# A change to a kernel

A Trainium2 kernel in Tile. Each change is traced through the code before it is run; then its result is given, and at the end why.

## The inputs

From the reference program:

~~~python
D_MODEL = 1024
BATCH = 1
SEQ = 2048
DEPTH = 1
CHUNK = 64
D_MIX = D_MODEL
D_ATT = D_MIX // 2
N_ATT_HEADS = 8
ATT_HEAD_DIM = D_ATT // N_ATT_HEADS
LEFT_CHUNKS = 8
BAND = (LEFT_CHUNKS + 1) * CHUNK
REL_CLIP = 128
D_GLA_V = D_MIX - D_ATT
N_GLA_HEADS = 4
D_GLA_K = D_GLA_V // 2
GLA_HEAD_K = D_GLA_K // N_GLA_HEADS
GLA_HEAD_V = D_GLA_V // N_GLA_HEADS
GLA_LOW_RANK = 16
GLA_TAU = 16.0
D_PLE = 256
LN_EPS = 1e-5
RMS_EPS = 1e-6
DEEPNORM_ALPHA = (2.0 * DEPTH) ** 0.25
DEEPNORM_BETA = (8.0 * DEPTH) ** -0.25
D_IN_PROJ = 4 * D_ATT + 2 * D_GLA_K + 2 * D_GLA_V + GLA_LOW_RANK
kernel_name = "hymba_chunked_attn_gla_deepnorm"
_first_inputs = setup_inputs
_narrow_inputs = setup_inputs
~~~

The reference program's inputs, by name, type and shape:

~~~text
x: float32 [1, 2048, 1024]
p: float32 [1, 1, 2048, 256]
ln_in_g: float32 [1024]
ln_in_b: float32 [1024]
w_in: float32 [1, 1024, 3600]
w_gla_gate: float32 [1, 16, 256]
b_gla_gate: float32 [1, 256]
rel_bias: float32 [1, 8, 257]
gla_norm_g: float32 [1, 4, 128]
w_out: float32 [1, 1024, 1024]
w_ple: float32 [1, 256, 1024]
w_ple_gate: float32 [1, 1024, 1024]
b_ple_gate: float32 [1, 1024]
ln_g: float32 [1, 1024]
ln_b: float32 [1, 1024]
~~~

## The kernel

This version passes the check below. Parts that the changes do not touch are left out, as marked.

~~~python
import heapq
from contextlib import ExitStack
import numpy as np
import concourse.bacc as bacc
import concourse.bass as bass
import concourse.tile as tile
from concourse import mybir
from concourse._compat import with_exitstack
from concourse.bass_utils import run_bass_kernel_spmd
import concourse._compat as _compat
def _quiet(msg, *args, **kwargs):
    kwargs.pop("level", None)
_compat.warn_once_per_call_stack = _quiet
_compat.log.warn_once_per_call_stack = _quiet
try:
    bass.log.warn_once_per_call_stack = _quiet
except Exception:
    pass
F32 = mybir.dt.float32
F32R = mybir.dt.float32r
I32 = mybir.dt.int32
AF = mybir.ActivationFunctionType
OP = mybir.AluOpType
AX = mybir.AxisListType
NEG = -1e30
ALPHA = 2.0 ** 0.25
NU = 61
DELAY = 1
LN_EPS = 1e-5
RMS_EPS = 1e-6
TAU_INV = 1.0 / 16.0
QSCALE = 0.125
@with_exitstack
def hymba_layer_kernel(
    ctx: ExitStack,
    tc: tile.TileContext,
    x: bass.AP,
    p: bass.AP,
    wi: bass.AP,
    wv: bass.AP,
    wo: bass.AP,
    wpg: bass.AP,
    wple: bass.AP,
    vec: bass.AP,
    lnrow: bass.AP,
    relr: bass.AP,
    wgate: bass.AP,
    out: bass.AP,
):
    nc = tc.nc
    seq = x.shape[0]
    NSB = seq // 1024
    base = ctx.enter_context(tc.tile_pool(name="base", bufs=1))
    pool_w = ctx.enter_context(tc.tile_pool(name="pool_w", bufs=8))
    pool_r = ctx.enter_context(tc.tile_pool(name="pool_r", bufs=2))
    pool_u = ctx.enter_context(tc.tile_pool(name="pool_u", bufs=NU))
    pool_p = ctx.enter_context(tc.tile_pool(name="pool_p", bufs=5))
    pool_t = ctx.enter_context(tc.tile_pool(name="pool_t", bufs=4))
    small = ctx.enter_context(tc.tile_pool(name="small", bufs=4))
    dram = ctx.enter_context(tc.tile_pool(name="dram", bufs=1, space=bass.MemoryType.DRAM))
    pproj = ctx.enter_context(tc.tile_pool(name="pproj", bufs=2, space=bass.MemoryType.PSUM))
    ptp = ctx.enter_context(tc.tile_pool(name="ptp", bufs=1, space=bass.MemoryType.PSUM))
    def U(name, dt=F32):
        return pool_u.tile([128, 512], dt, name=name, tag="u")
    clock = {"t": 0, "n": 0}
    pend = []
    lazy = []
    sides = []
    def defer(n, fn, heap=pend):
        clock["n"] += 1
        heapq.heappush(heap, (clock["t"] + n, clock["n"], fn))
    def run_pend(limit, heap=pend):
        while heap and heap[0][0] <= limit:
            heapq.heappop(heap)[2]()
    def step(sd):
        try:
            w = next(sd["gen"])
            sd["due"] += (1 if w is None else w) * sd["scale"]
            sd["done"] += 1
            if sd["done"] == sd["limit"]:
                sd["over"] = True
        except StopIteration:
            sd["over"] = True
    def tick():
        clock["t"] += 1
        run_pend(clock["t"])
        run_pend(clock["t"], lazy)
        for sd in list(sides):
            while not sd["over"] and sd["due"] <= clock["t"]:
                step(sd)
    def set_side(gen, scale=1.0, delay=0.0, limit=None, carry=False):
        sides.append({"gen": gen, "scale": scale, "due": clock["t"] + 1 + delay, "done": 0,
                      "limit": limit, "over": False, "carry": carry})
    def end_sides(every=False):
        for sd in list(sides):
            while not sd["over"] and (every or not sd["carry"]):
                step(sd)
        sides[:] = [sd for sd in sides if not sd["over"]]
    def end_pend():
        run_pend(1 << 60)
    hT_hi = [[None, None] for _ in range(8)]
    hT_lo = [[None, None] for _ in range(8)]
    mix = [[None, None] for _ in range(8)]
    ident = base.tile([128, 128], F32, name="ident")
    anti = base.tile([128, 128], F32, name="anti")
    jp = U("jp", I32)[:, 0:128]
    nc.gpsimd.iota(jp, pattern=[[1, 128]], base=0, channel_multiplier=-1)
    nc.gpsimd.tensor_scalar(ident, jp, 0.0, None, op0=OP.is_equal)
    nc.vector.tensor_scalar(anti, jp, 0.0, None, op0=OP.is_lt)
    nc.vector.memset(anti[64:128, 0:64], 0.0)
    vecs = base.tile([128, 30], F32, name="vecs")
    nc.sync.dma_start(vecs, vec)
    lng, lnb = vecs[:, 0:8], vecs[:, 8:16]
    gnorm, bgate = vecs[:, 24:28], vecs[:, 28:30]
    hbpg = base.tile([128, 8], F32, name="hbpg")
    nc.vector.tensor_scalar(hbpg, vecs[:, 16:24], 0.5, None, op0=OP.mult)
    nhalf = base.tile([128, 8], F32, name="nhalf")
    nc.vector.memset(nhalf, -0.5)
    state = [[base.tile([128, 128], F32, name=f"st{s}_{i}") for i in range(2)] for s in range(2)]
    for s in range(2):
        nc.vector.memset(state[s][0], 0.0)
    wgt = base.tile([128, 256], F32R, name="wgt")
    def copy_split(src, hi, lo, lo_eng):
        nc.vector.tensor_copy(hi, src)
        lo_eng.tensor_tensor(lo, src, hi.bitcast(F32), op=OP.subtract)
    def rstd_of(var, eps, n):
        v1 = small.tile([128, 4], F32, name="v1")
        nc.vector.tensor_scalar(v1[:, :n], var, eps, None, op0=OP.add)
        r = small.tile([128, 4], F32, name="rstd")
        nc.gpsimd.tensor_tensor(r[:, :n], v1[:, :n], nhalf[:, :n], op=OP.pow)
        return r
    def x_load(sb, g, blocks=range(4)):
        xs = []
        for b in blocks:
            t0 = sb * 1024 + g * 512 + b * 128
            xs.append([U("x"), U("x")])
            for hf in range(2):
                nc.sync.dma_start(xs[-1][hf], x[t0:t0 + 128, hf * 512:(hf + 1) * 512])
        return xs
    def pair_stat(sts):
        mv = small.tile([128, 2, 2], F32, name="bmv2")
        for b, st in enumerate(sts):
            nc.vector.bn_aggr(mv[:, b, :], st)
        return mv, rstd_of(mv[:, :len(sts), 1], LN_EPS, len(sts))
    def pair_nm(mv, r, n=2):
        nm = small.tile([128, 2], F32, name="nmr2")
        nc.vector.scalar_tensor_tensor(nm[:, :n], mv[:, :n, 0], -1.0, r[:, :n], op0=OP.mult, op1=OP.mult)
        return nm
    def x_stat(xs, blocks):
        sts = []
        for b in blocks:
            st = small.tile([128, 2, 6], F32, name="bst")
            for i, h in enumerate(xs[b]):
                nc.vector.bn_stats(st[:, i, :], h)
            sts.append(st)
            yield
        mr = pair_stat(sts)
        yield
        nm = pair_nm(*mr, len(sts))
        yield mr[1], nm
    def x_half(t, r, nm, b, eng):
        if eng is nc.scalar:
            nc.scalar.activation(t, t, AF.Identity, bias=nm[:, b:b + 1], scale=r[:, b:b + 1])
        else:
            eng.tensor_scalar(t, t, r[:, b:b + 1], nm[:, b:b + 1], op0=OP.mult, op1=OP.add)
    def x_norm(xs, on_act=False):
        for b in range(4):
            st = small.tile([128, 2, 6], F32, name="bst")
            for i, h in enumerate(xs[b]):
                nc.vector.bn_stats(st[:, i, :], h)
            mv = small.tile([128, 2], F32, name="bmv")
            nc.vector.bn_aggr(mv, st)
            r = rstd_of(mv[:, 1:2], LN_EPS, 1)
            yield
            if on_act:
                nm = small.tile([128, 1], F32, name="nmr")
                nc.vector.scalar_tensor_tensor(nm, mv[:, 0:1], -1.0, r[:, 0:1], op0=OP.mult, op1=OP.mult)
            for t in xs[b]:
                if on_act:
                    nc.scalar.activation(t, t, AF.Identity, bias=nm, scale=r[:, 0:1])
                else:
                    nc.vector.tensor_scalar(t, t, mv[:, 0:1], r[:, 0:1], op0=OP.subtract, op1=OP.mult)
            yield
    def ln_T(g, xs, pst, blocks=range(4)):
        c0 = blocks[0] * 128
        c = slice(c0, c0 + 128 * len(blocks))
        for k in range(8):
# ... lines 188 to 204 left out
    def w_cols(i):
        return order[i].shape[1] * order[i].shape[2]
    def w_tile(pool, dt, i, name, tag="w"):
        return pool.tile([128, 1088], dt, name=name, tag=tag)[:, 0:w_cols(i)].rearrange(
            "p (k c) -> p k c", c=order[i].shape[2])
    def w_flat(t):
        return t.rearrange("p k c -> p (k c)").bitcast(F32)
    def first_use(i):
        return keys.index(keys[i]) == i
    def w_load(i, pool=pool_r, tag="r"):
        if i >= len(order) or i in wt or not first_use(i):
            return
        wt[i] = w_tile(pool, F32, i, "wraw", tag)
        queued.append(nc.sync.dma_start(wt[i], order[i]).ins)
    def w_fetch(i):
        wt[i] = w_tile(pool_w, F32R, i, "whi"), w_tile(pool_w, F32R, i, "wlo")
        for n in range(2):
            nc.sync.dma_start(w_flat(wt[i][n]), kept[keys[i]][n])
    def w_keep(i):
        if keys.count(keys[i]) > 1:
            kept[keys[i]] = d = dram.tile([2, 128, w_cols(i)], F32, name="wkept%d" % i)
            for n in range(2):
                nc.sync.dma_start(d[n], w_flat(wt[i][n]))
    def w_split(i, part=None):
# ... lines 229 to 232 left out
        if not isinstance(wt[i], tuple):
# ... lines 234 to 237 left out
            else:
                nc.scalar.activation(hi, raw, AF.Copy)
            wt[i] = (raw, hi, None)
        if part in (None, "lo"):
# ... lines 242 to 246 left out
    def w_next(i):
        def rest():
            w_split(i)
            w_load(i + 2)
        w_split(i, "act")
        defer(2, rest, lazy)
    def w_done(i):
        del wt[i]
        defer(DELAY, lambda: w_next(i + 4), lazy)
    def gemm(i, ks, c0, rhs, evac, last, cols=slice(0, 512), ps=None, lo_last=False):
        w_split(i)
        hi, lo = wt[i]
        if ps is None:
            ps = pproj.tile([128, 512], F32, name="proj")
# ... lines 261 to 275 left out
    def h_rhs(g):
        return lambda k: (hT_hi[k][g], hT_lo[k][g])
    AQ, AK, AV, AG, GQ, GK, GV, GG = 0, 4, 8, 12, 16, 18, 20, 24
# ... lines 279 to 281 left out
    I = lambda *ns: [("i", n) for n in ns]
# ... lines 283 to 294 left out
    def take(n):
        c = cur[0]
        cur[0] += n
        return list(range(c, c + n))
    def load_rows():
        rows = []
        for i in range(2):
            for hf in range(2):
                t = pool_p.tile([128, 640], F32, name="rows", tag="p")
                nc.sync.dma_start(t[:, 0:512], bass.AP(
                    tensor=lnrow.tensor, offset=lnrow.offset + i * 1024 + hf * 512,
                    ap=[[0, 128], [1, 512]]))
                rows.append(t[:, 0:512])
        return rows
    def ln_store(sb, g, b, hf, y, rows, eng, mul=None):
        (mul or nc.vector).tensor_tensor(y, y, rows[hf], op=OP.mult)
        eng.tensor_tensor(y, y, rows[2 + hf], op=OP.add)
        ln_put(sb, g, b, hf, y)
    def ln_put(sb, g, b, hf, y):
        t0 = sb * 1024 + g * 512 + b * 128
        nc.sync.dma_start(out[t0:t0 + 128, hf * 512:(hf + 1) * 512], y)
    def ln_out(sb, g, rows, ys, pst):
        for b in range(4):
            st = small.tile([128, 2, 6], F32, name="bst")
# ... lines 319 to 327 left out
            mv = small.tile([128, 2], F32, name="bmv")
            nc.vector.bn_aggr(mv, st)
            nm = small.tile([128, 1], F32, name="nmu")
# ... lines 331 to 337 left out
            for hf in range(2):
                nc.vector.scalar_tensor_tensor(y[hf], y[hf], r[:, 0:1], rows[hf],
                                               op0=OP.mult, op1=OP.mult)
                nc.vector.tensor_tensor(y[hf], y[hf], rows[2 + hf], op=OP.add)
                ln_put(sb, g, b, hf, y[hf])
            yield
    def ln_last(sb, g, rows, ys, pst):
        st = [small.tile([128, 8, 6], F32, name="bst8") for _ in range(4)]
        y = [[U("ysb"), U("ysb")] for _ in range(4)]
        pss = {}
        def part(b, ks, ps):
            c = lambda k: slice(k % 4 * 128, k % 4 * 128 + 128)
            for k in ks:
                nc.tensor.transpose(ps[:, c(k)], ys[k][:, b * 128:(b + 1) * 128], ident)
            for k in ks:
                nc.vector.bn_stats(st[b][:, k, :], ps[:, c(k)])
        sc = {}
        def scale(b0):
            mv, r = pair_stat(st[b0:b0 + 2])
            nm = pair_nm(mv, r)
            for b in range(2):
                sc[b0 + b] = mv[:, b, 0:1], r[:, b:b + 1], nm[:, b:b + 1]
        def norm(b, hf):
            src = pss[b] if hf else y[b][0]
            nc.scalar.activation(y[b][hf], src, AF.Identity, bias=sc[b][2], scale=sc[b][1])
        def fin(b, hf, eng, mul=None):
            norm(b, hf)
            ln_store(sb, g, b, hf, y[b][hf], rows, eng, mul)
        for b in range(4):
            ps = pst(0)
            part(b, range(4), ps)
            nc.scalar.activation(y[b][0], ps, AF.Copy)
            yield 3
        yield 2
# ... lines 372 to 391 left out
        TT = lambda eng, b, hf, i, op: eng.tensor_tensor(y[b][hf], y[b][hf], rows[2 * i + hf], op=op)
        for b in range(2, 4):
            part(b, [6], pss[b])
        TT(nc.vector, 1, 1, 0, OP.mult)
        for b in range(2, 4):
            part(b, [7], pss[b])
        mv, r = pair_stat(st[2:])
        for b in range(2):
            nc.vector.scalar_tensor_tensor(y[2 + b][1], pss[2 + b], mv[:, b, 0:1], rows[1],
                                           op0=OP.subtract, op1=OP.mult)
        nm = pair_nm(mv, r)
        TT(nc.gpsimd, 1, 1, 1, OP.add)
        ln_put(sb, g, 1, 1, y[1][1])
        for b in (1, 0):
            nc.scalar.activation(y[2 + b][0], y[2 + b][0], AF.Identity, bias=nm[:, b:b + 1], scale=r[:, b:b + 1])
        for b in range(2):
            nc.vector.scalar_tensor_tensor(y[2 + b][1], y[2 + b][1], r[:, b:b + 1], rows[3],
                                           op0=OP.mult, op1=OP.add)
            ln_put(sb, g, 2 + b, 1, y[2 + b][1])
        TT(nc.gpsimd, 3, 0, 0, OP.mult)
        TT(nc.vector, 2, 0, 0, OP.mult)
        TT(nc.vector, 2, 0, 1, OP.add)
        ln_put(sb, g, 2, 0, y[2][0])
        TT(nc.vector, 3, 0, 1, OP.add)
        ln_put(sb, g, 3, 0, y[3][0])
    def silu_evac(ps, k, g, first):
        t = U("t")
        nc.scalar.activation(t, ps, AF.Tanh, scale=0.5)
        if first:
            mix[k][g] = U("mix")
            nc.vector.scalar_tensor_tensor(mix[k][g], t, 1.0, ps, op0=OP.add, op1=OP.mult)
        else:
            nc.vector.scalar_tensor_tensor(t, t, 1.0, ps, op0=OP.add, op1=OP.mult)
            nc.vector.scalar_tensor_tensor(mix[k][g], t, 0.5, mix[k][g], op0=OP.mult, op1=OP.mult)
    Fd = dram.tile([8, 64, 768], F32, name="relrows")
    khist = dram.tile([4, 2, 128, 512], F32, name="khist")
    vhist = dram.tile([2, 4, 2, 128, 512], F32, name="vhist")
    def rel_load():
        ext = pool_t.tile([128, 6, 256], F32, name="ext", tag="t").rearrange("p a b -> p (a b)")[0:8, 0:768]
        nc.sync.dma_start(ext[:, 511:767], relr[:, 0:256])
        return ext
    def rel_rows(ext):
        nc.vector.memset(ext[:, 767:768], 0.0)
        nc.vector.tensor_copy(ext[:, 0:511], ext[:, 511:512].to_broadcast([8, 511]))
        nc.scalar.dma_start(Fd, ext[:, None, :].to_broadcast([8, 64, 768]))
    def gla_phase(sb):
        es = ExitStack()
        gps = es.enter_context(tc.tile_pool(name="glaps", bufs=1, space=bass.MemoryType.PSUM))
        glrT = [U("glrT", F32R), U("glrT", F32R)]
        for t in glrT:
            nc.gpsimd.memset(t.bitcast(F32), 0.0)
        att = []
        ps_tp = lambda: ptp.tile([128, 512], F32, name="tp")
        ps_kv = lambda: gps.tile([128, 512], F32, name="kvp")
        ins = {}
        def ev_q(u):
            def ev(ps):
                ins[u, "q"] = U("gq")
                nc.scalar.activation(ins[u, "q"], ps, AF.Copy, scale=QSCALE)
            return ev
        def ev_k(u):
            def ev(ps):
                ins[u, "k"] = U("gk")
                nc.scalar.activation(ins[u, "k"], ps, AF.Copy)
            return ev
        def gemm_v(i, u, b0, lo_last=False, last=False):
            g = u % 2
            w_split(i)
            w_split(i + 1)
            nw = max(256, order[i].shape[2])
            W = [wt[i + n] if nw > 256 else [t.rearrange("p (k a) c -> p k (a c)", a=2) for t in wt[i + n]]
                 for n in range(2)]
            if b0 == 0:
                ins[u, "v"] = [U("gv").rearrange("p (b c) -> p b c", c=256) for _ in range(2)]
                if nw > 256:
                    ins[u, "g"] = U("glr")
            j = 0
            for b in (b0, b0 + 1):
                if nw > 256 or b == b0:
                    ps = pproj.tile([128, 512], F32, name="proj")
                c0 = 0 if nw > 256 else b % 2 * 256
                job = [[(k, hT_hi, 0), (k, hT_lo, 0), (k, hT_hi, 1)] for k in range(8)]
                if lo_last:
                    job = [x[:2] for x in job] + [x[2:] for x in job]
                job = sum(job, [])
                for n, (k, h, m) in enumerate(job):
                    nc.tensor.matmul(ps[:, c0:c0 + nw], lhsT=h[k][g][:, b * 128:(b + 1) * 128],
                                     rhs=W[k // 4][m][:, k % 4, :], start=(n == 0), stop=(n == 23))
                    j += 1
                    if j % 8 == 0:
                        tick()
                if nw > 256:
                    defer(1, lambda ps=ps, b=b: ev_vg(ps, u, b))
            if last:
                w_done(i)
                w_done(i + 1)
            if nw == 256:
                v = ins[u, "v"][b0 // 2].rearrange("p b c -> p (b c)")
                defer(1, lambda: nc.scalar.activation(v, ps, AF.Copy))
        def ev_vg(ps, u, b):
            v, gl = ins[u, "v"][b // 2][:, b % 2, :], ins[u, "g"]
            nc.scalar.activation(v, ps[:, 0:256], AF.Copy)
            nc.scalar.activation(gl[:, b * 16:b * 16 + 16], ps[:, 256:272], AF.Copy)
            if b == 3:
                defer(3, lambda: ev_g(u % 2, gl))
        def ev_g(g, gl):
            p2 = ps_tp()
            for b in range(4):
                nc.tensor.transpose(p2[0:16, b * 128:(b + 1) * 128], gl[:, b * 16:b * 16 + 16], ident)
            hl = glrT[g]
            nc.scalar.activation(hl[0:16, :], p2[0:16, :], AF.Copy)
            nc.scalar.activation(hl[64:80, :], p2[0:16, :], AF.Copy)
            nc.vector.tensor_tensor(hl[32:48, :], p2[0:16, :], hl[0:16, :].bitcast(F32), op=OP.subtract)
        half = [slice(0, 64), slice(64, 128)]
        gated = {}
        def gates(s, g):
            eL, en, L, kd = (U(n) for n in ("eL", "en", "L", "kd"))
            z = ps_tp()
            nc.tensor.matmul(z, lhsT=wgt[:, s * 128:(s + 1) * 128], rhs=glrT[g], start=True, stop=True)
            bg = bgate[:, s:s + 1]
            yield 1
            nc.scalar.activation(eL, z, AF.Abs, bias=bg)
            nc.scalar.activation(eL, eL, AF.Exp, scale=-1.0)
            nc.vector.tensor_scalar(en, z, bg, 0.0, op0=OP.add, op1=OP.min)
            yield 2
            nc.scalar.activation(eL, eL, AF.Ln, bias=1.0)
            yield 2.2
            nc.vector.tensor_tensor(en, en, eL, op=OP.subtract)
            nc.vector.tensor_tensor_scan(L, mask, en, 0.0, OP.mult, OP.add)
            yield 1.5
            nc.scalar.activation(eL, L, AF.Exp, scale=TAU_INV)
            nc.scalar.activation(en, L, AF.Exp, scale=-TAU_INV)
            Le = c42(L)[:, :, :, 63]
            W = small.tile([128, 4, 2], F32, name="W")
            nc.vector.tensor_tensor(W[:, :, 0], Le[:, :, 0], Le[:, :, 1], op=OP.add)
            nc.vector.tensor_copy(W[:, :, 1], Le[:, :, 1])
            dA = small.tile([128, 4, 2], F32, name="dA")
            yield 1.2
            kn = pool_t.tile([128, 6, 256], F32, name="kn", tag="t").rearrange(
                "p a b -> p (a b)")[:, 0:768].rearrange("p (b a t) -> p b a t", b=4, a=3)
            nc.vector.tensor_tensor(c42(kd), W[:, :, :, None].to_broadcast([128, 4, 2, 64]), c42(L),
                                    op=OP.subtract)
            nc.vector.tensor_tensor(kn[:, :, 1, :], Le[:, :, 0:1].to_broadcast([128, 4, 64]),
                                    c42(L)[:, :, 0, :], op=OP.subtract)
            nc.scalar.activation(dA[:, :, 0], W[:, :, 0], AF.Exp, scale=TAU_INV)
            nc.scalar.activation(dA[:, :, 1], Le[:, :, 0], AF.Exp, scale=TAU_INV)
            yield 1.5
            nc.scalar.activation(kd, kd, AF.Exp, scale=TAU_INV)
            nc.scalar.activation(kn[:, :, 1, :], kn[:, :, 1, :], AF.Exp, scale=TAU_INV)
            gated[s, g] = eL, en, kd, kn, dA
        def c42(t):
            return t.rearrange("p (b c t) -> p b c t", c=2, t=64)
        def unit(s, g, before):
            yield from before
            u = 2 * s + g
            q, k = ins.pop((u, "q")), ins.pop((u, "k"))
            v = ins.pop((u, "v"))
            eL, en, kd, kn, dA = gated.pop((s, g))
            qf, kf, qp, qn = (U(n) for n in ("qf", "kf", "qp", "qn"))
            nc.vector.tensor_tensor(kd, kd, k, op=OP.mult)
            nc.vector.tensor_tensor(qf, q, eL, op=OP.mult)
            yield 2
            nc.vector.tensor_tensor(kn[:, :, 0:3:2, :], c42(k), c42(en), op=OP.mult)
            nc.vector.tensor_tensor(kn[:, :, 1, :], kn[:, :, 1, :], c42(k)[:, :, 0, :], op=OP.mult)
            p2 = ps_kv()
            for b in range(4):
                nc.tensor.transpose(p2[:, b * 128:(b + 1) * 128], kd[:, b * 128:(b + 1) * 128], ident)
            kdT = U("kdT")
            nc.scalar.activation(kdT, p2, AF.Copy)
            yield 1.5
            nc.vector.tensor_tensor(qn, q, en, op=OP.mult)
            nc.vector.tensor_tensor(kf, k, eL, op=OP.mult)
            yield 1
            kv = ps_kv()
            for b in range(4):
                for h, r in enumerate(half):
                    nc.tensor.matmul(kv[r, b * 128:(b + 1) * 128],
                                     lhsT=kdT[:, b * 128 + 64 * h:b * 128 + 64 * h + 64],
                                     rhs=v[b // 2][:, b % 2, h * 128:(h + 1) * 128], start=True, stop=True)
            kvs = U("kvs")
            nc.scalar.activation(kvs, kv, AF.Copy)
            sts = fixed("sts").rearrange("p (b d) -> p b d", d=128)
            st = [state[s][g], sts[:, 0, :], sts[:, 1, :], sts[:, 2, :], state[s][1 - g]]
            nc.vector.tensor_copy(c42(qp)[:, :, 0, :], c42(qf)[:, :, 0, :])
            nc.vector.tensor_tensor(c42(qp)[:, :, 1, :], c42(qf)[:, :, 1, :],
                                    dA[:, :, 1:2].to_broadcast([128, 4, 64]), op=OP.mult)
            for b in range(4):
                nc.vector.scalar_tensor_tensor(st[b + 1], st[b], dA[:, b, 0:1], kvs[:, b * 128:(b + 1) * 128],
                                               op0=OP.mult, op1=OP.add)
            yield 2
            C = [gps.tile([128, 4, 128], F32, name=f"CN{h}") for h in range(2)]
            N = [gps.tile([128, 4, 128], F32, name=f"O{h}")[:, :, 0:64] for h in range(2)]
            for b in range(4):
                t0 = b * 128
                for c, o, t in ((0, 0, 0), (2, 1, 1), (1, 0, 1)):
                    for h, r in enumerate(half):
                        nc.tensor.matmul(C[h][half[o], b, t * 64:t * 64 + 64], lhsT=kn[r, b, c, :],
                                         rhs=qf[r, t0 + t * 64:t0 + t * 64 + 64], start=True, stop=True)
                for o in range(2):
                    t1 = slice(t0 + o * 64, t0 + o * 64 + 64)
                    for h, r in enumerate(half):
                        nc.tensor.matmul(N[h][half[o], b, :], lhsT=kf[r, t1], rhs=qn[r, t1],
                                         start=True, stop=True)
            for h in range(2):
                nc.scalar.activation(att[h][half[0]], C[h][half[0]], AF.Copy)
                nc.scalar.activation(att[h][half[1], :, 64:128], C[h][half[1], :, 64:128], AF.Copy)
            for h in range(2):
                for o, r in enumerate(half):
                    c = slice(64 * o, 64 * o + 64)
                    nc.vector.copy_predicated(att[h][r, :, c],
                                              anti.bitcast(I32)[r, None, c].to_broadcast([64, 4, 64]),
                                              N[h][r])
            yield 4
            O = [gps.tile([128, 4, 128], F32, name=f"O{h}") for h in range(2)]
            for b in range(4):
                for h, r in enumerate(half):
                    nc.tensor.matmul(O[h][:, b, :], lhsT=qp[r, b * 128:(b + 1) * 128], rhs=st[b][r, :],
                                     start=(b == 0), stop=False, skip_group_check=True)
            for b in range(4):
                for h in range(2):
                    nc.tensor.matmul(O[h][:, b, :], lhsT=att[h][:, b, :],
                                     rhs=v[b // 2][:, b % 2, h * 128:(h + 1) * 128],
                                     start=False, stop=True, skip_group_check=True)
            yield 1
            set_side(tail(s, g, O), carry=True)
        def tail(s, g, O):
            sq = [U(f"sq{h}").rearrange("p (b d) -> p b d", b=4) for h in range(2)]
            for h in range(2):
                nc.scalar.activation(sq[h], O[h], AF.Square)
            yield 2
            rs = []
            for h in range(2):
                ss = small.tile([128, 4], F32, name="ss")
                nc.vector.tensor_reduce(ss, sq[h], axis=AX.X, op=OP.add)
                nc.vector.tensor_scalar(ss, ss, 1.0 / 128.0, None, op0=OP.mult)
                rs.append(rstd_of(ss, RMS_EPS, 4))
            yield 4
            for h in range(2):
                nc.vector.tensor_tensor(sq[h], O[h], rs[h][:, :, None].to_broadcast([128, 4, 128]),
                                        op=OP.mult)
            yield 3
            for h in range(2):
                p2 = gps.tile([128, 4, 128], F32, name=f"O{h}").rearrange("p a b -> p (a b)")
                for b in range(4):
                    nc.tensor.transpose(p2[:, b * 128:(b + 1) * 128], sq[h][:, b, :], ident)
                mix[4 + 2 * s + h][g] = U("mix")
                nc.scalar.activation(mix[4 + 2 * s + h][g], p2, AF.Copy,
                                     scale=gnorm[:, 2 * s + h:2 * s + h + 1])
                yield 2
        a = take(4)
        b4 = take(4)
        gg = take(2)
        def four(idx, s, g):
            u = 2 * s + g
            for b0 in (0, 2):
                gemm_v(idx[0], u, b0, last=(g == 1 and b0 == 2))
            gemm(idx[2], 8, 0, h_rhs(g), ev_q(u), g == 1)
            gemm(idx[3], 8, 0, h_rhs(g), ev_k(u), g == 1)
        def head(idx):
            names = ("O0", "O1", "tp")
            n = [0]
            def bank():
                n[0] += 1
                m = names[n[0] % 3]
                return ps_tp() if m == "tp" else gps.tile([128, 4, 128], F32, name=m).rearrange(
                    "p a b -> p (a b)")
            pss = [gps.tile([128, 4, 128], F32, name=f"CN{i}").rearrange("p a b -> p (a b)")
                    for i in range(2)]
            lo, hi = slice(0, 256), slice(256, 512)
            E = mybir.EngineType
            xs = edge["x0"]
            def side():
                yield from ln_T(0, xs, bank, range(2, 4))
                for b0 in (0, 2):
                    for v in x_stat(edge["x"], (b0, b0 + 1)):
                        pass
                    yield
                    for b in range(2):
                        for hf in range(2):
                            x_half(edge["x"][b0 + b][hf], *v, b, nc.scalar)
                    yield
                wgr = gate.pop()
                for r in (0, 32, 64):
                    r = slice(r, r + 16)
                    nc.vector.tensor_copy(wgt[r, :], wgr[r, :])
                nc.vector.tensor_tensor(wgt[r, :], wgr[r, :], wgt[r, :].bitcast(F32), op=OP.subtract)
                rel_rows(edge.pop("ext"))
                for _ in ln_T(1, edge["x"], bank):
                    yield 2
            with tc.manual_schedule(engines={E.DVE, E.Activation, E.Pool}):
                st = [x_stat(xs, (b,)) for b in range(2)]
                for _ in range(2):
                    next(st[0])
                next(st[1])
                r, nm = next(st[0])
                next(st[1])
                x_half(xs[0][0], r, nm, 0, nc.scalar)
                x_half(xs[0][1], r, nm, 0, nc.vector)
                r, nm = next(st[1])
                x_half(xs[1][0], r, nm, 0, nc.scalar)
                x_half(xs[1][1], r, nm, 0, nc.vector)
                w_split(0, "dve")
                for k, _ in enumerate(ln_T(0, xs, bank, range(0, 2))):
                    if k == 1:
                        w_split(1, "act")
                w_split(0, "lo")
                w_split(1, "lo")
                w_split(2, "act")
                st = [x_stat(xs, (b,)) for b in (2, 3)]
                for _ in range(2):
                    next(st[0])
                next(st[1])
                v2 = next(st[0])
                x_half(xs[2][0], *v2, 0, nc.scalar)
                next(st[1])
                v = next(st[1])
                x_half(xs[3][0], *v, 0, nc.scalar)
                x_half(xs[2][1], *v2, 0, nc.vector)
                x_half(xs[3][1], *v, 0, nc.vector)
                w_split(2, "lo")
                w_split(3, "act")
                w_split(3, "lo")
                w_load(4)
                w_load(5)
                set_side(side(), delay=8, scale=0.9)
                gemm_v(idx[0], 0, 0, True)
                for m in (2, 3):
                    gemm(idx[m], 8, 0, h_rhs(0), None, False, lo, pss[m - 2], True)
                gemm_v(idx[0], 0, 2)
                for m in (2, 3):
                    gemm(idx[m], 8, 0, h_rhs(0), (ev_q, ev_k)[m - 2](0), False, hi, pss[m - 2])
                end_sides()
                end_pend()
        turn = [0]
        def ps_any():
            turn[0] += 1
            return gps.tile([128, 4, 128], F32, name=("CN0", "CN1", "O0", "O1")[turn[0] % 4]).rearrange(
                "p a b -> p (a b)")
        yield ps_any
        if sb:
            four(a, 0, 0)
        else:
            head(a)
        fixed = lambda name, dt=F32: pool_p.tile([128, 640], dt, name=name, tag="p")[:, 0:512]
        mask = fixed("smask")
        nc.gpsimd.memset(mask, 1.0)
        nc.gpsimd.memset(mask.rearrange("p (c t) -> p c t", t=64)[:, :, 0:1], 0.0)
        for h in range(2):
            t = fixed(f"att{h}")
            nc.gpsimd.memset(t, 0.0)
            att.append(t.rearrange("p (b t) -> p b t", b=4))
        end_sides()
        end_pend()
        set_side(unit(0, 0, gates(0, 0)))
        for idx, s, g in ((a, 0, 1), (b4, 1, 0), (b4, 1, 1)):
            early = gates(s, g)
            set_side(early, delay=14 if s else 21, carry=True)
            four(idx, s, g)
            end_sides()
            sides[:] = [sd_ for sd_ in sides if sd_["gen"] is not early]
            end_pend()
            set_side(unit(s, g, early))
        for n in range(2):
            for g in range(2):
# ... lines 756 to 759 left out
        def close():
            end_sides(True)
            es.close()
        edge["close"] = close
    def attn_phase(sb):
        es = ExitStack()
        aps = None
        Q = {}
        K = {}
        V = {}
        def ev_q(pr, g):
            def ev(ps):
                qh = [U("qh", F32R), U("qh", F32R)]
                ql = [U("ql", F32R), U("ql", F32R)]
                for h in range(2):
                    r = slice(64 * h, 64 * h + 64)
                    for d in (h, 1 - h):
                        o = slice(64 * d, 64 * d + 64)
                        nc.scalar.activation(qh[h][o, :], ps[r, :], AF.Copy, scale=QSCALE)
                    for d in (h, 1 - h):
                        o = slice(64 * d, 64 * d + 64)
# ... lines 781 to 785 left out
        def ev_k(pr, g):
            def ev(ps):
                for h in range(2):
                    K[pr, g, h] = t = U("k", F32R)
                    r = slice(64 * h, 64 * h + 64)
                    o = slice(64 - 64 * h, 128 - 64 * h)
                    nc.scalar.activation(t[r, :], ps[r, :], AF.Copy)
                    nc.vector.tensor_tensor(t[o, :], ps[r, :], t[r, :].bitcast(F32), op=OP.subtract)
                    if g == 1 and sb + 1 < NSB:
                        nc.sync.dma_start(khist[pr, h], t.bitcast(F32))
            return ev
        def gemm_v(i, pr, g, last):
            w_split(i)
            w_split(i + 1)
            W = [[t.rearrange("p (k a) c -> p k (a c)", a=2) for t in wt[i + n]] for n in range(2)]
            for bp in range(2):
                ps = pproj.tile([128, 512], F32, name="proj")
# ... lines 803 to 815 left out
        def ev_v(ps, pr, g, bp):
            p4 = ps.rearrange("p (b e c) -> p b e c", b=2, e=2)
            for e in range(2):
                if bp == 0:
                    V[pr + e, g] = U("v")
                t = V[pr + e, g]
                nc.scalar.activation(t.rearrange("p (b c) -> p b c", c=128)[:, 2 * bp:2 * bp + 2, :],
                                     p4[:, :, e], AF.Copy)
                if bp and (e or g and sb + 1 < NSB):
                    nc.sync.dma_start(vhist[sb % 2, pr + e, g], t)
        def v_load(pr, g):
            V[pr, g] = t = U("v")
            nc.sync.dma_start(t, vhist[(sb if g >= 0 else sb - 1) % 2, pr, g % 2])
        def hist(pr, h):
            if sb == 0:
                return
            K[pr, -1, h] = t = U("k", F32R)
            nc.sync.dma_start(t.bitcast(F32), khist[pr, h])
            if h == 0:
                v_load(pr, -1)
        bias = {}
        def load_bias(pr, h):
            f = Fd[:]
            bias[pr, h] = t = pool_p.tile([128, 640], F32, name="bias", tag="p")
            nc.gpsimd.memset(t[64:128, 0:64], NEG)
            nc.gpsimd.memset(t[0:64, 576:640], NEG)
            with tc.issue_after(queued[-1]):
                for r0 in (0, 64):
                    nc.sync.dma_start(t[r0:r0 + 64, r0:r0 + 576], bass.AP(
                        tensor=f.tensor, offset=f.offset + (2 * pr + h) * 64 * 768 + 127,
                        ap=[[767, 64], [1, 576]]))
        steps = [(pr, g, h, qp, a) for pr in range(4) for g in range(2) for qp in range(2)
                 for h in range(2) for a in range(2)]
        st = {}
# ... lines 850 to 852 left out
        def blk(n):
            pr, g, h, qp, a = steps[n]
            i = sb * 8 + g * 4 + 2 * qp + a
            return i, min(i, 4) + 1
        def S(n):
            pr, g, h, qp, a = steps[n]
            qh, ql = Q[pr, g]
            i, nkb = blk(n)
            j = 2 * qp + a
            ncol = nkb * 128
            ps = aps.tile([128, 1024], F32, name="S")
# ... lines 864 to 877 left out
            P = pool_p.tile([128, 640], F32, name="P", tag="p")
            s4 = small.tile([128, 4], F32, name="s4")
            nc.vector.tensor_tensor_reduce(P[:, :ncol], ps[:, 512 - n_prev:512 + n_cur],
                                           bias[pr, h][:, 640 - ncol:640], 1.0, -3e38,
                                           OP.add, OP.max, s4[:, 0:1])
            nc.vector.tensor_scalar(s4[:, 1:2], s4[:, 0:1], -1.0, None, op0=OP.mult)
            nc.scalar.activation(P[:, :ncol], P[:, :ncol], AF.Exp, bias=s4[:, 1:2], scale=1.0,
                                 accum_out=s4[:, 2:3])
            st[n] = (P, s4)
        def norm(n):
            ncol = blk(n)[1] * 128
            P, s4 = st[n]
            nc.vector.reciprocal(s4[:, 3:4], s4[:, 2:3])
            nc.gpsimd.tensor_scalar(P[:, :ncol], P[:, :ncol], s4[:, 3:4], 1.0,
                                    op0=OP.mult, op1=OP.mult)
        def T(n):
            a = steps[n][4]
            i, nkb = blk(n)
            P, _ = st.pop(n)
            if a == 0:
                pts[n // 2] = pool_t.tile([128, 6, 256], F32, name="PT", tag="t")
# ... lines 899 to 902 left out
            for b0 in range(0, nkb, 3):
                nb = min(3, nkb - b0)
                ps = aps.tile([128, 3, 128], F32, name="PT", bufs=2)
# ... lines 906 to 910 left out
                else:
                    nc.scalar.activation(pt[:, ks, cs], ps[:, :nb, :], AF.Copy)
        def PV(n):
            pr, g, _, qp, _ = steps[n]
            i, _ = blk(n - 1)
            pt = pts.pop(n // 2 - 1), pts.pop(n // 2)
            if qp == 0:
                pvs[pr, g] = aps.tile([128, 512], F32, name="PV")
# ... lines 919 to 921 left out
            for m, b in enumerate(ks):
# ... lines 923 to 925 left out
                for h in range(2):
                    r = slice(64 * h, 64 * h + 64)
                    nc.tensor.matmul(pv[r, qp * 256 + c0:qp * 256 + c1],
                                     lhsT=V[pr, gi][:, kb * 128 + 64 * h:kb * 128 + 64 * h + 64],
                                     rhs=pt[h][:, b - k0, c0:c1], start=(m == 0), stop=(m == len(ks) - 1))
            if qp == 1:
                nc.vector.scalar_tensor_tensor(mix[pr][g], pvs.pop((pr, g)), 0.5, mix[pr][g],
                                               op0=OP.mult, op1=OP.mult)
        def attn():
            N = len(steps)
            for n in range(N + 4):
                if 0 <= n - 1 < N:
                    norm(n - 1)
                if n < N:
                    pr, g, h, qp, a = steps[n]
                    if pr % 2 and n % 8 == 0:
                        v_load(pr, g)
                    if g == 1 and qp == 1 and a == 1 and pr < 3:
                        S(n)
                        load_bias(pr + 1, h)
# ... lines 946 to 955 left out
        def gate(i, pr, g):
            gemm(i, 8, 0, h_rhs(g), lambda ps: silu_evac(ps, pr, g, True), g == 1)
        for pr in range(4):
            odd = pr % 2
            idx = take(4)
            for g in range(2):
# ... lines 962 to 981 left out
                if aps is None:
                    edge.pop("close")()
                    aps = es.enter_context(tc.tile_pool(name="attnps", bufs=1, space=bass.MemoryType.PSUM))
# ... lines 985 to 997 left out
    def mix_split(g):
        for k in (4, 5, 0, 1, 2, 3, 6, 7):
            mh[k][g] = U("mh", F32R)
            if g == 1 and k < 4:
                ml[k][g] = pool_p.tile([128, 640], F32R, name="mlp", tag="p")[:, 0:512]
            else:
                ml[k][g] = U("ml", F32R)
            nc.scalar.activation(mh[k][g], mix[k][g], AF.Copy)
            nc.vector.tensor_tensor(ml[k][g], mix[k][g], mh[k][g].bitcast(F32), op=OP.subtract)
            yield
    edge = {}
    def out_phase(sb):
        es = ExitStack()
        ops = es.enter_context(tc.tile_pool(name="outps", bufs=1, space=bass.MemoryType.PSUM))
        ps_tq = lambda: ops.tile([128, 512], F32, name="tq", bufs=3)
# ... lines 1013 to 1015 left out
        def p_T(g):
            big = lambda name, dt: pool_t.tile([128, 6, 256], dt, name=name, tag="t")
# ... lines 1018 to 1024 left out
            for k in range(2):
# ... lines 1026 to 1029 left out
                c = slice(k * 512, (k + 1) * 512)
                nc.scalar.activation(h_[:, c], ps, AF.Copy)
                nc.vector.tensor_tensor(l_[:, c], ps, h_[:, c].bitcast(F32), op=OP.subtract)
                pT[k] = (h_[:, c], l_[:, c])
                yield
        def ev_r(s, g):
            def ev(ps):
                t = U("t")
                nc.vector.scalar_tensor_tensor(t, hT_hi[s][g].bitcast(F32), ALPHA, ps,
                                               op0=OP.mult, op1=OP.add)
                nc.vector.scalar_tensor_tensor(t, hT_lo[s][g].bitcast(F32), ALPHA, t,
                                               op0=OP.mult, op1=OP.add)
                nc.scalar.activation(hT_hi[s][g], t, AF.Copy)
                nc.vector.tensor_tensor(hT_lo[s][g], t, hT_hi[s][g].bitcast(F32), op=OP.subtract)
            return ev
        def ev_ple(s):
            def ev(ps):
                ple[s] = U("ple")
                nc.scalar.activation(ple[s], ps, AF.Copy)
            return ev
        def r_sum(s, g):
            y = ys[g][s] = U("y")
            nc.gpsimd.tensor_tensor(y, hT_hi[s][g].bitcast(F32), hT_lo[s][g].bitcast(F32), op=OP.add)
        def ev_y(s, g, cols=slice(0, 512)):
            def ev(ps):
                t = U("t")[:, cols]
                nc.scalar.activation(t, ps[:, cols], AF.Tanh, scale=0.5, bias=hbpg[:, s:s + 1])
                nc.vector.scalar_tensor_tensor(t, t, 1.0, ple[s][:, cols], op0=OP.add, op1=OP.mult)
                if ys[g][s] is not None:
                    y = ys[g][s][:, cols]
                    nc.vector.scalar_tensor_tensor(y, t, 0.5, y, op0=OP.mult, op1=OP.add)
                    return
                y = ys[g][s] = U("y")
                nc.vector.scalar_tensor_tensor(y, t, 0.5, hT_hi[s][g].bitcast(F32),
                                               op0=OP.mult, op1=OP.add)
                nc.vector.tensor_tensor(y, y, hT_lo[s][g].bitcast(F32), op=OP.add)
            return ev
        wos = take(8)
# ... lines 1068 to 1079 left out
        for g in range(2):
# ... lines 1081 to 1085 left out
                def side():
                    yield from p_T(1)
                    if nxt:
                        yield from x_norm(xs, True)
                set_side(side(), scale=3)
            else:
                rows = load_rows()
                def side():
                    if nxt:
                        yield from ln_T(0, xs, ps_tq)
                        edge["x"] = x_load(sb + 1, 1)
                    yield from ln_out(sb, 0, rows, ys[0], ps_tq)
                    if nxt:
                        yield from x_norm(edge["x"], True)
                set_side(side(), scale=1.0 if nxt else 1.1)
                if not nxt:
                    bank = lambda n: ptp.tile([128, 512], F32, name="tp") if n else ps_tq()
# ... lines 1103 to 1110 left out
            def half(hf, s):
                c = slice(hf * 256, hf * 256 + 256)
                gemm(idx[s], 8, 0, h_rhs(g), ev_y(s, g, c), hf == 1, c)
            E = mybir.EngineType
# ... lines 1115 to 1140 left out
            def side(ps_tp=ps_any):
                yield from ln_T(1, edge["x"], ps_tp)
                yield from ln_out(*edge["out"], ps_tp)
# ... lines 1144 to 1148 left out
_INS = ["x", "p", "wi", "wv", "wo", "wpg", "wple", "vec", "lnrow", "relr", "wgate"]
# ... lines 1150 to 1152 left out
    def slabs(w):
        k, n = w.shape
        return c(w.reshape(k // 128, 128, n // 128, 128).transpose(2, 1, 0, 3))
# ... lines 1156 to 1176 left out
def build(ins, body):
    nc = bacc.Bacc("TRN2", target_bir_lowering=False, num_devices=1)
    args = [nc.dram_tensor(f"in_{n}_dram", ins[n].shape, mybir.dt.from_np(ins[n].dtype),
                           kind="ExternalInput").ap() for n in _INS]
    seq = ins["x"].shape[0]
    o = nc.dram_tensor("out_0_dram", (seq, 1024), F32, kind="ExternalOutput").ap()
    with tile.TileContext(nc) as tc:
        body(tc, *args, o)
    nc.finalize()
    return nc
def kernel(**inputs):
    ins = _layout(inputs)
    nc = build(ins, hymba_layer_kernel)
    r = run_bass_kernel_spmd(nc, [{f"in_{n}_dram": ins[n] for n in _INS}], core_ids=[0])
    return r.results[0]["out_0_dram"].reshape(1, -1, 1024)
~~~

## The check

Each version is built for the chip and then run in the instruction-level simulator with its race detector on. The run must end, and the outputs must be finite and agree with the reference within bounds. A version can fail by a data race, a semaphore race, a deadlock, NaN or inf, wrong values, a read of memory that it has not written, or a refusal by the build. The simulator fills memory that was never written with NaN and refuses most reads of bytes that still belong to an earlier tile. Tile gives a tile its slot at its first write; tiles of one tag take their slots in the order in which the code first writes them, while other ready work may be reordered; a deadlock over slots is found when the kernel is built. The race detector takes semaphore waits and drains, with what follows from them, as order. Queue order serves between TensorE's matmuls and transposes, except in the row-tile case below; on another engine it does not order a compute instruction's write after an earlier compute instruction's read, whatever the distance. It also counts as data races, when nothing orders them, two engines on one PSUM bank and 32-partition quadrant, reads included; two matmuls from different row tiles of one tiling mode into one bank and quadrant; and two Pool instructions in which different Q7 cores both read or both write the same 16 partitions, the cores being counted from each operand's start partition. A wait on an engine's compute instruction covers its earlier compute instructions. Most reads of SBUF or PSUM bytes last written under another tensor's name are refused, padding included.

## Change 1, to the kernel above

~~~diff
--- before.py
+++ after.py
@@ -24,7 +24,7 @@
 AX = mybir.AxisListType
 NEG = -1e30
 ALPHA = 2.0 ** 0.25
-NU = 61
+NU = 53
 DELAY = 1
 LN_EPS = 1e-5
 RMS_EPS = 1e-6
~~~

### Trace

1. The diff has one hunk: `NU = 61` becomes `NU = 53`. The name is used once, in `pool_u = ctx.enter_context(tc.tile_pool(name="pool_u", bufs=NU))`. All tiles made by `U(...)` share tag "u", shape [128, 512] and 2 KiB per partition, so the tag drops from 61 slots to 53. No PSUM bank, semaphore, shape or index is named.

2. Space. The pool shrinks by 8 x 2 KiB = 16 KiB per partition, from 122 KiB to 106 KiB. A refusal for lack of SBUF is not brought closer.

3. Data hazards. Does a smaller slot count let a tile overwrite a live one? Tile hands a slot out only when the earlier tile is released, after all its accessors, and generates the waits for this. Reuse is ordered, so no race or stale read follows. What remains is whether more than 53 tiles must be live at once.

4. Long-lived tiles first. `hT_hi` and `hT_lo` are 8 x 2 each, 32 arrays of 512 fp32 columns. Their allocation lies in the partly left out `ln_T`, so the pool has to be inferred from printed sizes. With 61 slots: pool_u 122 KiB, pool_w 8 x 4.25 = 34, pool_r 8.5, pool_p 5 x 2.5 = 12.5, pool_t 4 x 6 = 24, together 201 KiB before base and small. The Trainium skill gives about 208 KiB usable per partition. Another 64 KiB for hT cannot fit elsewhere; pool_p and pool_t have 5 and 4 slots. So the 32 hT tiles can only be in tag "u".

5. How long do they live? `ev_r` reads `hT_hi[s][g]` and `hT_lo[s][g]`, and writes them again in place in the output phase; `h_rhs(g)` and `r_sum` or `ev_y` read them after that. They therefore hold 32 slots through GLA, attention and the first part of the output phase.

6. Next, `mix`. `mix[k][g] = U("mix")` stands in `silu_evac` for k = 0..3, and `mix[4 + 2 * s + h][g] = U("mix")` in `tail` for k = 4..7. That is 16 tiles, each read last by `mix_split(g)`. Towards the end of attention 32 + 16 = 48 slots are held, leaving 5 of 53.

7. Attention, pair 3, g = 1. Per group `ev_q` makes two `qh` and two `ql`: 4. `ev_k` makes `K[pr, g, h]`, 2 per group; g = 1 also needs the g = 0 keys, because a block looks back up to four blocks (`min(i, 4) + 1`): 4. `V` adds one per group. In the second superblock, `hist` adds 2 keys and one V for group -1. Added up, these are 48 + 4 + 6 + 3 = 61, which equals the old constant exactly, though they need not all be live at once. The order of some of these writes is in left-out lines, so the total is a sign rather than the proof by itself.

8. Can the output phase settle it from printed lines? `mix_split(0)` makes `mh[k][0] = U("mh", F32R)` and `ml[k][0] = U("ml", F32R)` for all eight k, since the pool_p branch needs `g == 1 and k < 4`: 16 tiles. These are operands of the output projection, whose contraction covers all eight k and which is repeated for eight output slabs (`wos = take(8)`), with only two `pproj` banks. No mh or ml of g = 0 can be released before all sixteen are written.

9. Count at the last of these writes: 32 hT + 16 split tiles + 8 `mix[k][1]`, not yet split = 56. If g = 1 was already split, each mix would have been replaced by at least one `mh`, so the count does not fall. Even with `mix[3][1]` set aside as late, it is 55. Against 61 this fits; against 53 it does not.

10. Does reordering free anything? Tiles of one tag are first written in code order, and the readers that would release slots need the tiles still waiting. The projection waits for the last mh/ml, which waits for a slot held until the projection and `ev_r` run. The cycle is closed on every schedule.

11. Weighing: the shortage may already bite in attention, and at the latest at `mix_split(0)`. No value is computed wrongly before that, and the scheduler meets the lack of slots while building. The forecast is a deadlock over slots of tag "u".

Verdict before the run: it deadlocks (chance of passing: 3 in 100).

### Result

The version deadlocked.

~~~text
DeadlockException: Deadlock detected!
Tile ql_3949 (needed by I-3956, InstTensorScalarPtr from kernel.py::781) is waiting for a slot of tag 'u' of pool 'pool_u' (bufs=53); all of that tag's slots are held by hh_198, hh_207, hh_218, hh_227, hh_236, hh_245, hh_254, hh_263, hh_551, hh_581, hh_608, hh_629, hh_644, hh_671, hh_692, hh_711, hl_199, hl_208, hl_219, hl_228, hl_237, hl_246, hl_255, hl_264, hl_552, hl_582, hl_609, hl_630, hl_645, hl_672, hl_693, hl_712, k_3309, k_3312, k_3682, k_3686, mix_1193, mix_1224, mix_1504, mix_1549, mix_1785, mix_1805, mix_2058, mix_2090, mix_2646, mix_2717, mix_3160, mix_3223, qh_3946, qh_3947, ql_3 [cut]
Tile whi_4090 (needed by I-4091, InstActivation from kernel.py::239) is waiting for a slot of tag 'w' of pool 'pool_w' (bufs=8); all of that tag's slots are held by whi_3690, whi_3869, whi_3871, whi_3963, wlo_3717, wlo_3897, wlo_3904, wlo_3973.
Tile proj_4010 (needed by I-4011, InstMatmult from kernel.py::267) is waiting for a slot of tag 'proj' (without tag= or offset=, a tile's tag is its name) of pool 'pproj' (bufs=2); all of that tag's slots are held by proj_3860, proj_3958.
Tile wraw_4135 (needed by I-4136, InstDMACopy from kernel.py::218) is waiting for a slot of tag 'r' of pool 'pool_r' (bufs=2); all of that tag's slots are held by wraw_3909, wraw_3978.
Tile S_4094 (needed by I-4095, InstMatmult from kernel.py::874) is waiting for a slot of tag 'S' (without tag= or offset=, a tile's tag is its name) of pool 'attnps' (bufs=1); all of that tag's slots are held by S_4057.
Tile PV_4267 (needed by I-4268, InstMatmult from kernel.py::928) is waiting for a slot of tag 'PV' (without tag= or offset=, a tile's tag is its name) of pool 'attnps' (bufs=1); all of that tag's slots are held by PV_3929.
If the tiles on a line above must be live at the same time, raise bufs= for their tag or give some of them another tag.
  line 1189, in kernel: nc = build(ins, hymba_layer_kernel)
  line 1183, in build: with tile.TileContext(nc) as tc:
~~~

## Why change 1 failed

Another version passed the same check. Against the failing version (the hunks that bear on the fault; 3 others are left out):

~~~diff
--- before.py
+++ after.py
@@ -24,7 +24,7 @@
 AX = mybir.AxisListType
 NEG = -1e30
 ALPHA = 2.0 ** 0.25
-NU = 53
+NU = 61
 DELAY = 1
 LN_EPS = 1e-5
 RMS_EPS = 1e-6
~~~

`NU = 53` leaves tag "u" too few slots. The message lists holders until it is cut: 16 `hh` and 16 `hl` make 32, then 4 `k` and 12 `mix` make 48, then `qh_3946` and `qh_3947` make 50, and then a `ql` whose number is cut. The remaining holders are cut off. `ql_3949` waits for a slot while every one of the 53 is taken.

In `ev_q` each group makes `qh = [U("qh", F32R), U("qh", F32R)]` and `ql = [U("ql", F32R), U("ql", F32R)]`; the instruction that stalls is the one writing the second `ql`. The hT tiles are needed by later projections and by `ev_r`, `mix` by `mix_split`, and the keys by the attention steps, which likely need the missing `ql` before they can release anything. The lines for `w`, `proj`, `r`, `S` and `PV` are work stalled likely behind it.

The rule comes from the message: where tiles that must be live at once hold all slots of a tag, raise `bufs=` or give some of them another tag. In the repair, `NU = 61` removes the shortage and cures it; the passing kernel had the same lines with those eight extra slots.

On a chip. The build stops while the instructions are being ordered, so no program exists and nothing reaches a chip.

The trace in hindsight. Steps 4, 6 and 7 decided it: 32 hT tiles in tag "u", `mix` beside them, and the `ev_q` and `ev_k` tiles of attention. The holder list confirms the 32 and the tag, which step 4 inferred because `ln_T` is left out.

Step 7's total of 61 is a peak never shown; at the stall 12 `mix` tiles were held, not its 16, and the stall came in attention. Step 11 allowed for that with "may already bite in attention", so the output phase of steps 8 to 10 was not reached. Its counts of 56 and 55 are not run, and rest on left-out lines for the order of the splits and projections. Step 9's 56 also leaves out `mix[7][0]`, which the last `ml` write still reads, so it is one short and holds only as a floor.

To carry over. When a change lowers `bufs` of a tag shared by many tiles, count the tiles of that tag that must be live together in each phase, long-lived ones first, and compare the sum with the new value.
